# A change to a kernel

A Trainium2 kernel in raw Bass. Each change is traced through the code before it is run; then its result is given, and at the end why.

## The inputs

From the reference program:

~~~python
D_MODEL = 1024
BATCH = 1
SEQ = 256
DEPTH = 4
N_MIXERS = 3
N_RET_LAYERS = (DEPTH + 2) // 3
N_CONV_LAYERS = (DEPTH + 1) // 3
N_ATTN_LAYERS = DEPTH // 3
RET_QK_DIM = 256
RET_HEADS = D_MODEL // RET_QK_DIM
RET_V_DIM = 2 * RET_QK_DIM
RET_CHUNK = 128
RET_ROPE_BASE = 10000.0
RET_QK_WIDTH = RET_HEADS * RET_QK_DIM
RET_V_WIDTH = RET_HEADS * RET_V_DIM
RET_IN_WIDTH = 2 * RET_QK_WIDTH + 2 * RET_V_WIDTH
CONV_WIDTH = 31
CONV_PAD = (CONV_WIDTH - 1) // 2
ATTN_HEAD_DIM = 64
ATTN_HEADS = D_MODEL // ATTN_HEAD_DIM
DILATION_GROUPS = ((128, 1), (512, 4), (2048, 16))
N_ATTN_GROUPS = len(DILATION_GROUPS)
ATTN_IN_WIDTH = N_ATTN_GROUPS * 3 * ATTN_HEADS * ATTN_HEAD_DIM
ROPE_THETA = 500000.0
ROT_DIM = ATTN_HEAD_DIM // 4
FFN_HIDDEN = -(-8 * D_MODEL // (3 * 256)) * 256
RMS_EPS = 1e-6
LN_EPS = 1e-5
MASK_VALUE = -1e30
DEPTH_2 = 2
N_META = 16
EPS = 1e-6
A_HEADS = 4
A_WIDTH = D_MODEL
A_HEAD_DIM = A_WIDTH // A_HEADS
A_CHUNK = 64
B_WIDTH = D_MODEL
B_BLOCKS = 8
def setup_inputs(seed=0):
    out = dict(first_inputs(seed))
    for name, value in second_inputs(seed + 1).items():
        if name != "x":
            out[name + "_2"] = value
    return out
def setup_inputs(seed=0):
    import zlib
    import numpy as np
    out = dict(_drawn_inputs(seed))
    spreads = {}
    factors = {'mlstm_norm_2': 4.501,
     'lru_conv_b_2': 8.0,
     'lru_b_r_2': 200.0,
     'lru_b_i_2': 64.0,
     'c_lambda_2': 8.0,
     'c_subln_2': 20.739,
     'norm_mlp_2': 2.836,
     'lru_w_r_2': 3.277}
    for name, (base, spread) in spreads.items():
        noise = np.random.default_rng([zlib.crc32(name.encode()), seed]).standard_normal(out[name].shape)
        drawn = base * np.exp(spread * noise) if base else spread * noise
        out[name] = __import__('jax').numpy.asarray(drawn.astype(out[name].dtype))
    for name, factor in factors.items():
        out[name] = (out[name] * factor).astype(out[name].dtype)
    return out
~~~

## The kernel

This version passes the check below. Parts that the changes do not touch are left out, as marked.

~~~python
from contextlib import ExitStack
import math
import concourse.bass as bass
from concourse import mybir
import numpy as np
F32 = mybir.dt.float32
F32R = mybir.dt.float32r
ALU = mybir.AluOpType
ACT = mybir.ActivationFunctionType
AX = mybir.AxisListType.X
P = 128
D = 1024
DC = D // P
S1 = 256
META = 16
# ... lines 16 to 18 left out
RET_HEADS, RET_QK, RET_V = 4, 256, 512
# ... lines 20 to 37 left out
SLOTS = 4
SUB = 4
SUBS = 4
SLOT_TILES = 11
class Phase:
    def __init__(self, name, units, tiles=8, upo=1, pairs=False, body=0):
        self.name, self.units, self.tiles, self.upo, self.pairs = name, units, tiles, upo, pairs
        self.outs = units // upo
        self.body = body or max(SLOTS, 2 * upo)
        self.slots = next(n for n in (4, 3) if self.body % n == 0)
        self.sps = -(-tiles // SUB)
        self.subs = next(n for n in (4, 6) if self.body * self.sps % n == 0)
def plan():
    seq = []
    for layer in range(DEPTH):
# ... lines 53 to 64 left out
    loads, split = [0] * SLOTS, [0] * SLOTS
    for ph, after in zip(seq, seq[1:] + [None]):
        ph.out0, ph.pair0, ph.sub0, ph.after = out, pair, sub, after
        ph.chunkwise = ph.name.startswith("ffn_in")
        if after:
            after.before = ph
        ph.loads0, ph.split0 = list(loads), list(split)
# ... lines 72 to 82 left out
    first, second = {}, {}
# ... lines 84 to 87 left out
    half = 8
# ... lines 89 to 135 left out
        return np.ascontiguousarray(np.concatenate(list(parts.values()), 1), dtype=np.float32), where
# ... lines 137 to 150 left out
def build(nc, dram, out, const_at):
    at_a, at_b, at_c = const_at
    phases = plan()
    ph = {x.name: x for x in phases}
    with ExitStack() as ctx:
# ... lines 156 to 162 left out
        w_hi = [sbr(f"weights_hi{s}", [P, SUB, P]) for s in range(SUBS)]
        w_lo = [sbr(f"weights_lo{s}", [P, SUB, P]) for s in range(SUBS)]
# ... lines 165 to 178 left out
        rstd = sb("rstd", [P, S2])
# ... lines 180 to 187 left out
        PS = ctx.enter_context(nc.psum_tensor("acc", [P, 8, 512], F32))
# ... lines 189 to 193 left out
        proj1 = chunks(arena, 0, 48, S1)
        proj1_r = chunks(arena_r, 0, 48, S1)
# ... lines 196 to 203 left out
        part = chunks(arena, 24576, 2, S2)
# ... lines 205 to 214 left out
        ident, mean, ones, swap = const("ident"), const("mean"), const("ones"), const("swap")
# ... lines 216 to 224 left out
        split_ready = sem("split_ready")
        sub_multiplied = sem("sub_multiplied")
# ... lines 227 to 231 left out
        scaled = sem("post_scaled")
        out_evacuated = sem("out_evacuated")
# ... lines 234 to 237 left out
        squares_ready = sem("squares_ready")
        sum_ready = sem("sum_ready")
        rstd_ready = sem("rstd_ready")
# ... lines 241 to 249 left out
        FREE_BANKS, FREE_PAIRS, FREE_SUBS = 4, 2, 4
        def multiplied(phase, units):
            return units * phase.sps + (FREE_SUBS + phase.sub0)
        def evacuated(phase, n=None):
            return FREE_BANKS + phase.out0 + (phase.outs if n is None else n)
# ... lines 255 to 262 left out
        def spread(row, n):
            return row.unsqueeze(1).to_broadcast((row.shape[0], n, row.shape[1]))
# ... lines 265 to 267 left out
        ret_decay = region(arena, 64 * S1, RET_HEADS, 512)
        ret_p = region(arena, 72 * S1, 2, 512)
        ret_exp = region(arena, 72 * S1, 4, 512)
        ret_sq = region(arena, 76 * S1, 4, S1)
        ret_o = region(arena, 80 * S1, 4, S1)
        ret_hi = [proj1_r[:, 32 + n, :] for n in range(16)]
        ret_lo = [proj1_r[:, (2 * (n // 4) + n % 2) + (8 if n % 4 >= 2 else 0), :] for n in range(16)]
# ... lines 275 to 330 left out
        lam_s = chunks(arena, 64 * S2, 1, 2 * C_QK + 8)[:, 0, :]
        neg_lam = small[:, 30:31]
        subln = small[:, 31:32]
# ... lines 334 to 340 stand in the diff
        ab_sem = sems("ab_", "gate_sums log_in log_ready rows_ready floor_in floor_ready turned cols_ready v_turned "
                             "v_ready run_ready shifted w_ready scores_ready p_ready num_ready den_abs h_ready "
                             "squares_ready sum_ready rstd_ready mixed")
# ... lines 344 to 346 left out
        att_rounded, c_scaled, c_rounded = sem("att_rounded"), sem("c_output_scaled"), sem("c_output_rounded")
        c_sem = sems("c_", "lam_in lam_exp rotated roped v_staged v_turned v_ready scores_ready max_ready p_ready "
                           "pd_ready p_turned pt_ready o_ready squares_ready sum_ready rstd_ready mixed")
# ... lines 350 to 355 stand in the diff
        @block.sync
        def _(sp):
# ... lines 358 to 361 left out
            def load(phase, slot, unit):
                n = phase.tiles * P
                sp.dma_start(raw[slot][:, 0:phase.tiles, :].rearrange("p k f -> p (k f)"),
                             dram[phase.name][unit, :, 0:n]).then_inc(weights_loaded[slot], 16)
            for phase in phases:
                for s in range(phase.slots):
                    if phase.split0[s]:
                        sp.wait_ge(split_ready, phase.split0[s])
                    load(phase, s, s)
                with sp.Fori(1, phase.units // phase.slots) as i:
                    for s in range(phase.slots):
                        sp.wait_ge(split_ready, i * (phase.slots * phase.sps) + (phase.sub0 + (s - phase.slots + 1) * phase.sps))
# ... lines 374 to 397 left out
        def _(pe):
            def product(acc, hi, lo, src, first, last):
                src_hi, src_lo = src
                nc.tensor.matmul(acc, hi, src_hi, start=first, stop=False)
                nc.tensor.matmul(acc, hi, src_lo, start=False, stop=False)
                return nc.tensor.matmul(acc, lo, src_hi, start=False, stop=last)
            def multiply(phase, i, u, acc, src, ready=None):
                for k in range(phase.tiles):
                    kk = (u % phase.upo) * phase.tiles + k
                    sub = u * phase.sps + k // SUB
                    if k % SUB == 0:
                        pe.wait_ge(split_ready, i * (phase.body * phase.sps) + (phase.sub0 + sub + 1))
                    if ready:
                        pe.wait_ge(*ready(kk))
                    last = product(acc, w_hi[sub % phase.subs][:, k % SUB, :], w_lo[sub % phase.subs][:, k % SUB, :], src(kk),
# ... lines 413 to 422 stand in the diff
                            if u % 2 == 0:
                                pe.wait_ge(free, i * (body // 2) + (first_free + u // 2))
# ... lines 425 to 433 stand in the diff
                    pe.wait_ge(squares_ready, first + c + 1)
                    nc.tensor.matmul(PS[:, 4, 0:n], mean, sq[:, c % 4, 0:n], start=(c == 0), stop=(c == DC - 1))\
                        .then_inc(square_summed, 1)
            def post_sum(k, n, phase=None):
                chunks_added = DC if phase is None else DC - 1
# ... lines 439 to 443 left out
                last.then_inc(sum_ready, 1)
            def gated_pairs(phase, layer, src, ready):
                first = DC * (2 * layer + 1)
                for c in range(DC):
                    pe.wait_ge(split_ready, phase.sub0 + c + 1)
# ... lines 449 to 452 left out
                    last.then_inc(sub_multiplied, 1)
                def turn(i, again):
                    for u in range(phase.body):
# ... lines 456 to 460 left out
                        if not again and u == 0:
                            pe.wait_ge(square_summed, FREE_SQUARES + first + DC)
                            nc.tensor.matmul(PS[:, 3, 0:S1], mean, square_sum, start=True, stop=True).then_inc(mean_ready, 1)
# ... lines 464 to 502 stand in the diff
                    for u in range(phase.body):
                        g = u // 4
                        if u % 4 == 0:
                            pe.wait_ge(out_evacuated, i * (2 * groups) + (FREE_BANKS + phase.out0 + 2 * g - 2))
                        for s in range(phase.sps):
                            k = (u % 4) * phase.sps + s
                            sub = u * phase.sps + s
                            pe.wait_ge(split_ready, i * (phase.body * phase.sps) + (phase.sub0 + sub + 1))
# ... lines 511 to 513 left out
                            for t in range(2):
                                acc = PS[:, 2 * g + t, :]
# ... lines 516 to 519 left out
                            last.then_inc(sub_multiplied, 1)
            def conv(src, ready):
                C = conv_sem
# ... lines 523 to 553 left out
            def attention(src, ready):
# ... lines 555 to 570 left out
                def scores(i, it):
                    if it == 0:
                        pe.wait_ge(A["roped"], i * 3)
                    tile = slice(it * P, (it + 1) * P)
                    for g, (keys, at) in enumerate(((slice(0, S1), 0), (tile, S1), (tile, S1 + P))):
                        for e in range(2):
                            rows = slice(64 * e, 64 * e + 64)
                            last = nc.tensor.matmul(PS[:, 2 + 2 * it + e, at:at + keys.stop - keys.start],
                                                    att_q[rows, g, tile], att_k[rows, g, keys], start=True, stop=True)
                    last.then_inc(A["scores_ready"], 1)
# ... lines 581 to 774 left out
                                nc.tensor.matmul(PS[:, 5, 0:S2], mean, c_sq, start=True, stop=True).then_inc(A["sum_ready"], 1)
# ... lines 776 to 799 left out
            pe.sem_inc(sub_multiplied, FREE_SUBS)
# ... lines 801 to 804 left out
            def hidden(hi, lo, name):
                return (lambda k: (hi[:, k, :], lo[:, k, :])), (lambda k: (part_lo, hidden0[name] + k + 1))
            for layer in range(DEPTH):
                norm_sum(4 * layer, S1)
                src, ready = normed(2 * layer, S1)
                if layer % 3 == 0:
# ... lines 811 to 820 stand in the diff
                                  lambda k: (conv_sem["split"], k + 1))
                else:
                    attention(src, ready)
                    dense_outputs(ph["att_out"], lambda k: (att_hi[:, k, :], att_lo[:, k, :]), S1,
# ... lines 825 to 853 left out
        def _(act):
            chain = [0]
            def step(ins):
                chain[0] += 1
                ins.then_inc(act_chain, 1)
                act.wait_ge(act_chain, chain[0])
            def split_part(phase, i, u, j):
                slot = u % phase.slots
                n = min(SUB, phase.tiles - j * SUB)
                sub = u * phase.sps + j
                if j == 0:
                    act.wait_ge(weights_loaded[slot], i * (16 * phase.body // phase.slots)
                                + 16 * (phase.loads0[slot] + u // phase.slots + 1))
                act.wait_ge(sub_multiplied, i * (phase.body * phase.sps) + (phase.sub0 + sub + 1))
                nc.scalar.activation(w_hi[sub % phase.subs][:, 0:n, :], raw[slot][:, j * SUB:j * SUB + n, :], ACT.Copy)\
                    .then_inc(hi_ready, 1)
# ... lines 870 to 878 stand in the diff
                for u in range(phase.body):
                    if u + 1 < phase.body:
                        split(phase, turns - 1, u + 1)
                    elif phase.after:
# ... lines 883 to 886 left out
            def wait_unit(phase, i, u):
                act.wait_ge(sub_multiplied, i * (phase.body * phase.sps) + multiplied(phase, u + 1))
            def evacuate(phase, dst, n, func=ACT.Copy):
                def unit(i, u):
                    wait_unit(phase, i, u)
                    nc.scalar.activation(dst[:, i * phase.body + u, 0:n], PS[:, u % SLOTS, 0:n], func).then_inc(out_evacuated, 1)
                stream(phase, unit)
            def evacuate_values(j, phase):
                groups = phase.body // 4
                def unit(i, u):
                    g = u // 4
                    if j == 0 and u % 4 == 1:
                        act.wait_ge(ret_sem["exponent_ready"], 4)
                        nc.scalar.activation(ret_decay[:, i * groups + g, :], ret_exp[:, i * groups + g, :], ACT.Exp)\
                            .then_inc(ret_sem["decay_ready"], 1)
# ... lines 902 to 904 left out
                    act.wait_ge(ret_sem["roped"], 8 * j + 8)
                    for t in range(2):
# ... lines 907 to 927 stand in the diff
                    for u in range(phase.body):
                        if u + 1 < phase.body or not last:
                            split(phase, i, u + 1)
                        elif phase.after:
# ... lines 932 to 941 left out
            def square_h(k, phase, scaled_by=None, number=0):
                per = phase.body // phase.upo
                def unit(i, u):
                    if u % phase.upo < phase.upo - 1:
                        return
                    o = u // phase.upo
                    act.wait_ge(out_evacuated, i * per + evacuated(phase, o + 1))
                    act.wait_ge(y_added, i * per + (FREE_SQUARES - per + DC * post_index(k) + o + 1))
                    nc.scalar.activation(sq[:, o, :], h[:, i * per + o, :], ACT.Square).then_inc(y_squared, 1)
                    if scaled_by:
                        weight, col = scaled_by
                        nc.scalar.activation(xn_hi[S2][:, :, :][:, bass.ds(i * per + o, 1), :].rearrange("p c t -> p (c t)"),
                                             h[:, i * per + o, :], ACT.Copy,
                                             scale=param(weight, col, DC)[:, bass.ds(i * per + o, 1)]).then_inc(xh_ready, 1)
# ... lines 956 to 987 left out
            def gated_pairs(phase, layer):
# ... lines 989 to 991 left out
                def rounded(i, q, slot):
                    act.wait_ge(pair_done, i * 2 + (FREE_PAIRS + phase.pair0 + q + 1))
                    nc.scalar.activation(hid_hi[:, i * 2 + q, :], ffn_part[:, slot, :], ACT.Copy).then_inc(part_hi, 1)
# ... lines 995 to 1006 left out
                turns = phase.units // phase.body
# ... lines 1008 to 1024 left out
                turn(turns - 1, phase.after)
                rounded(turns - 1, 1, 1)
            def decay():
# ... lines 1028 to 1046 stand in the diff
                    q = u // 2
                    if u % 2 == 0:
                        wait_unit(phase, i, u)
                        nc.scalar.activation(silu[:, q, 0:S1], PS[:, u, 0:S1], ACT.Sigmoid,
                                             bias=param("conv_b_in", DC, DC)[:, bass.ds(i * 2 + q, 1)]).then_inc(gate_ready, 1)
# ... lines 1052 to 1058 left out
            def conv():
                C = conv_sem
                act.wait_ge(C["centered"], 1)
                nc.scalar.activation(conv_sq[:, :, :], conv_acc[:, :, :], ACT.Square).then_inc(C["squares_ready"], 1)
# ... lines 1063 to 1066 left out
                for c in range(DC):
                    nc.scalar.activation(conv_mix[:, c, :], conv_sq[:, c, :], ACT.Silu, bias=param("conv_ln_b", c),
                                         scale=param("conv_ln_g", c)).then_inc(C["mixed"], 1)
            def attention():
# ... lines 1071 to 1073 left out
                def exp(i, u):
                    act.wait_ge(A["max_ready"], i * 4 + (u - 3))
                    nc.scalar.activation(att_p[:, u % 2, :], att_s[:, u % 2, :], ACT.Exp, bias=att_max[:, u % 2, 1:2],
                                         scale=0.125, accum_out=att_den[:, u % 2:u % 2 + 1]).then_inc(A["p_ready"], 1)
                def scale_o(i, u):
# ... lines 1079 to 1081 left out
                    nc.scalar.activation(att_o[:, it, e * 64:(e + 1) * 64], PS[:, 7, S1 + u * 64:S1 + (u + 1) * 64], ACT.Copy,
                                         scale=att_rden[:, u % 2:u % 2 + 1]).then_inc(A["o_scaled"], 1)
# ... lines 1084 to 1187 left out
                def unit(i, u):
                    wait_unit(phase, i, u)
                    act.wait_ge(part_ready, i * phase.body + (hidden0[phase.name] - DEPTH * FFN + u + 1))
                    nc.scalar.activation(silu[:, u % 2, :], PS[:, u % SLOTS, 0:S2], ACT.Relu).then_inc(out_evacuated, 1)
# ... lines 1192 to 1254 left out
            for layer in range(DEPTH):
                if layer == 0:
                    step(nc.scalar.activation(lg, param("decay", 0, 16), ACT.Exp))
                    nc.scalar.activation(lg, lg, ACT.Ln, bias=one, scale=-1.0).then_inc(ret_sem["lg_ready"], 1)
# ... lines 1259 to 1262 left out
                if layer % 3 == 0:
                    j = layer // 3
                    evacuate(ph[f"ret_qk{layer}"], proj1, S1)
                    evacuate_values(j, ph[f"ret_v{layer}"])
# ... lines 1267 to 1274 stand in the diff
                    exp_tables()
                    conv()
                    exp_tables()
                    evacuate_y(4 * layer + 1, ph["conv_out"], bias="conv_b_out")
# ... lines 1279 to 1313 left out
        def _(dve):
            chain = [0]
            def step(ins):
                chain[0] += 1
                ins.then_inc(dve_chain, 1)
                dve.wait_ge(dve_chain, chain[0])
            stt = nc.vector.scalar_tensor_tensor
            def split_part(phase, i, u, j):
                slot = u % phase.slots
                n = min(SUB, phase.tiles - j * SUB)
                sub = u * phase.sps + j
                dve.wait_ge(hi_ready, i * (phase.body * phase.sps) + (phase.sub0 + sub + 1))
                nc.vector.tensor_tensor(w_lo[sub % phase.subs][:, 0:n, :], raw[slot][:, j * SUB:j * SUB + n, :],
                                        w_hi[sub % phase.subs][:, 0:n, :].bitcast(F32), ALU.subtract).then_inc(split_ready, 1)
# ... lines 1328 to 1336 stand in the diff
                            unit(i, u)
                for u in range(phase.body):
                    if u + 1 < phase.body:
                        split(phase, turns - 1, u + 1)
# ... lines 1341 to 1346 left out
            def wait_unit(phase, i, u):
                dve.wait_ge(sub_multiplied, i * (phase.body * phase.sps) + multiplied(phase, u + 1))
            def pre_norm(k, number, src, n, weight, col, residues=False):
                dve.wait_ge(rstd_ready, k + 1)
                def rest(c):
                    dve.wait_ge(xh_ready, DC * number + c + 1)
                    nc.vector.tensor_tensor(xn_lo[n][:, c, :], xt[:, c % 4, 0:n], xn_hi[n][:, c, :].bitcast(F32), ALU.subtract)\
                        .then_inc(x_split, 1)
                for c in range(DC):
                    if c >= 4:
                        dve.wait_ge(x_split, DC * number + c - 3)
                    out, value, scale = xt[:, c % 4, 0:n], src[:, c, 0:n], rstd[:, 0:n]
                    if residues:
                        out, value, scale = in_residues(out), by_residue(value), by_residue(scale)
# ... lines 1361 to 1365 left out
            def stream_late(phase, unit):
                turns = phase.units // phase.body
                def turn(i, first, last=False):
                    for u in range(phase.body):
# ... lines 1370 to 1375 left out
                        elif not first:
                            unit(i - 1, phase.body - 1)
                turn(0, True)
                with dve.Fori(1, turns - 1) as i:
# ... lines 1380 to 1386 stand in the diff
                if k >= 16 or k % 4 == 1:
                    step(nc.vector.memset(ssum[:, 0:n], 0.0))
                def output(i, u):
                    if u % phase.upo < phase.upo - 1:
# ... lines 1391 to 1394 left out
                    if unit:
                        unit(i, u)
                    dve.wait_ge(y_squared, i * per + (DC * post_index(k) + o + 1))
                    dve.wait_ge(y_added, i * per + (FREE_SQUARES + DC * post_index(k) + o))
# ... lines 1399 to 1405 stand in the diff
                def scale(c):
                    stt(y[:, c, 0:S1], y[:, c, 0:S1], param("norm_w", col + c), rstd[:, 0:S1], ALU.mult, ALU.mult).then_inc(scaled, 1)
                def rest(c):
                    dve.wait_ge(xh_ready, DC * number + c + 1)
                    stt(xn_lo[S1][:, c, :], x[:, c, :], param("norm_w", col + DC + c), xn_hi[S1][:, c, :].bitcast(F32),
                        ALU.mult, ALU.subtract).then_inc(x_split, 1)
                def add(c):
                    dve.wait_ge(scaled, posts + c + 1)
                    nc.vector.tensor_tensor(x[:, c, :], x[:, c, :], y[:, c, 0:S1], ALU.add).then_inc(x_ready, 1)
                split_part(phase, 0, 1, 1)
                dve.wait_ge(rstd_ready, k + 1)
# ... lines 1417 to 1438 left out
            def add_to_h(k, phase, scaled_by=None, number=0, factor=False):
                banks = SLOTS if phase.upo == 1 else 2
                per = phase.body // phase.upo
                def unit(i, u):
# ... lines 1443 to 1454 left out
                def rest(i, u):
                    o = u // phase.upo
                    m = i * per + o
                    weight, col = scaled_by
                    dve.wait_ge(xh_ready, i * per + (DC * number + o + 1))
                    stt(xn_lo[S2][:, bass.ds(m, 1), :].rearrange("p c t -> p (c t)"), h[:, m, :],
                        param(weight, col, DC)[:, bass.ds(m, 1)],
                        xn_hi[S2][:, bass.ds(m, 1), :].rearrange("p c t -> p (c t)").bitcast(F32), ALU.mult, ALU.subtract)\
                        .then_inc(x_split, 1)
# ... lines 1464 to 1468 left out
            def gated_pairs(phase, layer):
# ... lines 1470 to 1474 left out
                def rest(i, q, slot):
                    m = i * 2 + q
                    dve.wait_ge(part_hi, i * 2 + (FFN * layer + q + 1))
                    nc.vector.tensor_tensor(hid_lo[:, m, :], ffn_part[:, slot, :], hid_hi[:, m, :].bitcast(F32), ALU.subtract)\
                        .then_inc(part_lo, 1)
# ... lines 1480 to 1526 left out
            def square_relu(phase):
                first = hidden0[phase.name]
                def unit(i, u):
                    dve.wait_ge(out_evacuated, i * phase.body + evacuated(phase, u + 1))
                    nc.vector.tensor_tensor(part[:, u % 2, :], silu[:, u % 2, :], silu[:, u % 2, :], ALU.mult).then_inc(part_ready, 1)
                    dve.wait_ge(part_ready, i * phase.body + (first - DEPTH * FFN + u + 3))
                    m = i * phase.body + u
                    split_hidden(mlp_hi[:, m, :], mlp_lo[:, m, :], part[:, u % 2, :], i * phase.body, u, first)
                stream(phase, unit)
            def exponents(j):
                after, before = const("after"), const("before")
# ... lines 1538 to 1546 left out
            def rotate(j, phase):
                R = ret_sem
# ... lines 1549 to 1553 left out
                def begin(m, parity):
# ... lines 1555 to 1559 left out
                def end(m, parity):
                    x1, x2, t = parts(m, parity)
                    nc.vector.tensor_tensor(t[:, 2, :], x2, cos, ALU.mult).then_inc(R["half_rotated"], 1)
                    dve.wait_ge(R["half_rotated"], m * 2 + (16 * j + 2))
                    nc.vector.tensor_tensor(x1, t[:, 0, :], t[:, 1, :], ALU.subtract)
                    nc.vector.tensor_tensor(x2, t[:, 2, :], t[:, 3, :], ALU.add).then_inc(R["roped"], 1)
# ... lines 1566 to 1574 left out
                turns = phase.units // phase.body
                turn(0, True)
                with dve.Fori(1, turns - 1) as i:
                    turn(i, False)
# ... lines 1579 to 1612 stand in the diff
                mine = range(PE_TAPS, CONV_TAPS)
                half = len(mine) // 2
                def product(i, q):
                    u = 2 * q + 1
                    wait_unit(phase, i, u)
                    dve.wait_ge(gate_ready, i * 2 + (phase.pair0 + q + 1))
                    stt(conv_u[:, i * 2 + q, CONV_PAD:CONV_PAD + S1], PS[:, u, 0:S1],
                        param("conv_b_in", 0, DC)[:, bass.ds(i * 2 + q, 1)], silu[:, q, 0:S1], ALU.add, ALU.mult).then_inc(pair_done, 1)
                def taps(m, parity, numbers):
                    dve.wait_ge(pair_done, m + (FREE_PAIRS + phase.pair0 + 1))
                    for n in numbers:
                        w = param("conv_w_dw", 0, DC * CONV_TAPS)[:, bass.ds(m * CONV_TAPS + mine[n], 1)]
                        u = conv_u[:, m, mine[n]:mine[n] + S1]
                        acc = conv_odd[:, parity, :] if n % 2 else conv_acc[:, m, :]
# ... lines 1627 to 1654 left out
                turns = phase.units // phase.body
# ... lines 1656 to 1670 left out
                nc.vector.tensor_tensor(conv_sq, conv_acc, spread(rstd[:, 0:S1], DC), ALU.mult).then_inc(C["scaled"], 1)
# ... lines 1672 to 1794 left out
                def gated(hd):
                    for c in range(2):
                        last = nc.vector.tensor_tensor(ab_hh[:, c, :], ab_den[:, 1, :], PS[:, 3 + c, 0:S2], ALU.mult)
                    step(last)
                    nc.vector.tensor_tensor(ab_hh, ab_hh, proj2[:, 24 + 2 * hd:26 + 2 * hd, :], ALU.mult).then_inc(A["h_ready"], 1)
# ... lines 1800 to 1930 left out
                    nc.vector.tensor_tensor(c_k, c_k, c_t[:, 1, :], ALU.add).then_inc(A["roped"], 1)
# ... lines 1932 to 1999 left out
            def final_norm():
                dve.wait_ge(rstd_ready, 21)
                for c in range(DC):
                    stt(y[:, c, :], h[:, c, :], param("norm_final", c), rstd[:, :], ALU.mult, ALU.mult).then_inc(final_ready, 1)
# ... lines 2004 to 2009 left out
            stt(lam_t[:, 0, :], lam, -1.0, lam, ALU.mult, ALU.min).then_inc(lru_sem["lam_ready"], 1)
            for layer in range(DEPTH):
                j = layer // 3
                if layer == 0:
                    exponents(0)
                    split(phases[0], 0, 0)
                pre_norm(4 * layer, 2 * layer, x, S1, "norm_w", (4 * layer) * DC, layer % 3 == 2)
# ... lines 2017 to 2025 stand in the diff
                else:
                    attention()
                    sum_squares(4 * layer + 1, ph["att_out"], S1)
# ... lines 2029 to 2047 left out
def kernel(**inputs):
# ... lines 2049 to 2053 left out
    def units(w, halves=1):
        k, m = w.shape
        t = k // P // halves
        return np.ascontiguousarray(w.reshape(halves, t, P, m // P, P).transpose(3, 0, 2, 1, 4).reshape(m // P * halves, P, t * P))
    def interleaved(w):
# ... lines 2059 to 2064 stand in the diff
    (const_a, at_a), (const_b, at_b), (const_c, at_c) = constants()
    arrays = {"const_a": const_a, "const_b": const_b, "const_c": const_c}
    arrays["x"] = np.ascontiguousarray(a["x"][0].T.reshape(DC, P, S1).transpose(1, 0, 2))
    arrays["meta"] = np.ascontiguousarray(a["meta_tokens_2"].T.reshape(DC, P, META).transpose(1, 0, 2))
    for layer in range(DEPTH):
        j = layer // 3
        if layer % 3 == 0:
            u = units(a["ret_w_in"][j])
            arrays[f"ret_qk{layer}"] = np.ascontiguousarray(u[:16])
# ... lines 2074 to 2080 stand in the diff
            arrays["conv_out"] = units(a["conv_w_out"][0])
        else:
            u = units(a["attn_w_in"][0]).reshape(3, 3, DC, P, D)
# ... lines 2084 to 2099 left out
    for layer in range(2):
# ... lines 2101 to 2128 left out
~~~

## The check

Each version is built for the chip and then run in the instruction-level simulator with its race detector on. The run must end, and the outputs must be finite and agree with the reference within bounds. A version can fail by a data race, a semaphore race, a deadlock, NaN or inf, wrong values, a read of memory that it has not written, or a refusal by the build. The simulator fills memory that was never written with NaN and refuses most reads of bytes that still belong to an earlier tile. The race detector takes semaphore waits and drains, with what follows from them, as order. Queue order serves between TensorE's matmuls and transposes, except in the row-tile case below; on another engine it does not order a compute instruction's write after an earlier compute instruction's read, whatever the distance. It also counts as data races, when nothing orders them, two engines on one PSUM bank and 32-partition quadrant, reads included; two matmuls from different row tiles of one tiling mode into one bank and quadrant; and two Pool instructions in which different Q7 cores both read or both write the same 16 partitions, the cores being counted from each operand's start partition. A wait on an engine's compute instruction covers its earlier compute instructions. Most reads of SBUF or PSUM bytes last written under another tensor's name are refused, padding included.

## Change 1, to the kernel above

~~~diff
--- before.py
+++ after.py
@@ -334,7 +334,7 @@
         def sems(prefix, names):
             return {n: sem(prefix + n) for n in names.split()}
         ret_sem = sems("ret_", "lg_ready exponent_ready decay_ready half_rotated roped scores_ready p_ready "
-                               "o_ready squares_ready sum_ready rstd_ready gated split")
+                               "o_ready squares_ready squares_added sum_ready rstd_ready gated scaled rounded split")
         conv_sem = sems("conv_", "diag_ready taps_summed tapped folded acc_ready mean_ready centered squares_ready var_ready rstd_ready scaled mixed split")
         att_sem = sems("att_", "rotated roped v_staged v_turned v_ready scores_ready max_ready p_ready den_ready "
                                "p_turned pt_ready o_ready o_scaled o_turned mixed")
@@ -350,6 +350,8 @@
         FREE_SQUARES = 4
         hidden0 = {f"ffn_in{n}": FFN * n for n in range(DEPTH)}
         hidden0.update({f"mlp_in{n}": DEPTH * FFN + MLP * n for n in range(2)})
+        def ret_split(j, k):
+            return 7 * j + (k // 4 + 1 if k < 12 else k - 8)
         def post_index(k):
             return k // 2 if k < 16 else k - 9
         block = ctx.enter_context(nc.Block())
@@ -413,10 +415,10 @@
                                    kk == 0, kk == phase.upo * phase.tiles - 1)
                     if k % SUB == SUB - 1 or k == phase.tiles - 1:
                         last.then_inc(sub_multiplied, 1)
-            def dense(phase, src, n, free, first_free, ready):
+            def dense(phase, src, n, free, first_free, ready, begin=0):
                 body = phase.body
                 banks = SLOTS if phase.upo == 1 else 2
-                with pe.Fori(0, phase.units // body) as i:
+                with pe.Fori(begin, phase.units // body) as i:
                     for u in range(body):
                         o = u // phase.upo
                         if phase.pairs:
@@ -425,9 +427,9 @@
                         elif u % phase.upo == 0:
                             pe.wait_ge(free, i * (body // phase.upo) + (first_free + o))
                         multiply(phase, i, u, PS[:, o % banks, 0:n], src, ready if u < phase.upo else None)
-            def dense_outputs(phase, src, n, ready):
+            def dense_outputs(phase, src, n, ready, begin=0):
                 banks = SLOTS if phase.upo == 1 else 2
-                dense(phase, src, n, out_evacuated, FREE_BANKS + phase.out0 - banks + 1, ready)
+                dense(phase, src, n, out_evacuated, FREE_BANKS + phase.out0 - banks + 1, ready, begin)
             def norm_sum(k, n):
                 first = DC * (k // 2)
                 for c in range(DC):
@@ -464,39 +466,60 @@
                 turn(1, False)
                 with pe.Fori(2, phase.units // phase.body) as i:
                     turn(i, True)
+            def ret_scores(j, hd):
+                pe.wait_ge(ret_sem["roped"], 8 * j + 8)
+                acc = PS[:, 4 + hd % 2, :]
+                for kt in range(2):
+                    for c in range(2):
+                        last = nc.tensor.matmul(acc[:, kt * S1:(kt + 1) * S1],
+                                                proj1[:, 8 + 2 * hd + c, kt * P:(kt + 1) * P], proj1[:, 2 * hd + c, :],
+                                                start=(c == 0), stop=(c == 1))
+                last.then_inc(ret_sem["scores_ready"], 1)
             def retention(j, layer):
-                g_end = evacuated(ph[f"ret_g{layer}"])
                 R = ret_sem
-                pe.wait_ge(R["roped"], 8 * j + 8)
-                pe.wait_ge(out_evacuated, g_end)
-                def scores(hd):
-                    acc = PS[:, 4 + hd % 2, :]
-                    for kt in range(2):
-                        for c in range(2):
-                            last = nc.tensor.matmul(acc[:, kt * S1:(kt + 1) * S1],
-                                                    proj1[:, 8 + 2 * hd + c, kt * P:(kt + 1) * P], proj1[:, 2 * hd + c, :],
-                                                    start=(c == 0), stop=(c == 1))
-                    last.then_inc(R["scores_ready"], 1)
-                scores(0)
-                for hd in range(RET_HEADS):
-                    n = 4 * j + hd
-                    pe.wait_ge(R["p_ready"], n + 1)
-                    if hd >= 2:
-                        pe.wait_ge(R["gated"], n - 1)
+                phase = ph[f"ret_out{layer}"]
+                pe.wait_ge(out_evacuated, evacuated(phase, 0))
+                def weigh(hd, half):
                     first = 6 if hd % 2 == 0 else 2
-                    for e in range(4):
+                    for e in range(2 * half, 2 * half + 2):
                         acc = PS[:, first + e // 2, (e % 2) * S1:(e % 2 + 1) * S1]
                         for kt in range(2):
                             last = nc.tensor.matmul(acc, ret_v[:, kt, hd * RET_V + e * P:hd * RET_V + (e + 1) * P],
                                                     ret_p[:, hd % 2, kt * S1:(kt + 1) * S1], start=(kt == 0), stop=(kt == 1))
-                    last.then_inc(R["o_ready"], 1)
-                    if hd + 1 < RET_HEADS:
-                        scores(hd + 1)
-                    pe.wait_ge(R["squares_ready"], n + 1)
-                    for e in range(4):
-                        last = nc.tensor.matmul(PS[:, hd % 2, 0:S1], mean, ret_sq[:, e, :], start=(e == 0), stop=(e == 3))
+                    if half:
+                        last.then_inc(R["o_ready"], 1)
+                def mean_square(hd):
+                    pe.wait_ge(R["squares_added"], 4 * j + hd + 1)
+                    for e in range(2):
+                        last = nc.tensor.matmul(PS[:, hd % 2, 0:S1], mean, ret_sq[:, e, :], start=(e == 0), stop=(e == 1))
                     last.then_inc(R["sum_ready"], 1)
-                pe.wait_ge(R["gated"], 4 * j + 3)
+                def part_output(sub, o, quarter):
+                    pe.wait_ge(split_ready, phase.sub0 + sub + 1)
+                    for k in range(SUB):
+                        pe.wait_ge(R["split"], ret_split(j, SUB * quarter + k))
+                        last = product(PS[:, 4 + o, 0:S1], w_hi[sub % phase.subs][:, k, :], w_lo[sub % phase.subs][:, k, :],
+                                       (ret_hi[SUB * quarter + k], ret_lo[SUB * quarter + k]),
+                                       quarter == k == 0, quarter == SUB - 1 and k == SUB - 1)
+                    last.then_inc(sub_multiplied, 1)
+                for hd in range(RET_HEADS):
+                    pe.wait_ge(R["p_ready"], 4 * j + hd + 1)
+                    if hd >= 2:
+                        pe.wait_ge(R["gated"], 4 * j + hd - 1)
+                    weigh(hd, 0)
+                    if hd:
+                        mean_square(hd - 1)
+                    weigh(hd, 1)
+                    if hd + 2 < RET_HEADS:
+                        ret_scores(j, hd + 2)
+                part_output(0, 0, 0)
+                part_output(1, 0, 1)
+                mean_square(RET_HEADS - 1)
+                part_output(2, 1, 0)
+                part_output(3, 1, 1)
+                part_output(4, 0, 2)
+                part_output(5, 1, 2)
+                part_output(6, 0, 3)
+                part_output(7, 1, 3)
             def ret_values(phase, src):
                 groups = phase.body // 4
                 with pe.Fori(0, phase.units // phase.body) as i:
@@ -811,10 +834,12 @@
                     j = layer // 3
                     dense_outputs(ph[f"ret_qk{layer}"], src, S1, ready)
                     ret_values(ph[f"ret_v{layer}"], src)
+                    ret_scores(j, 0)
+                    ret_scores(j, 1)
                     dense_outputs(ph[f"ret_g{layer}"], src, S1, ready)
                     retention(j, layer)
                     dense_outputs(ph[f"ret_out{layer}"], lambda k: (ret_hi[k], ret_lo[k]), S1,
-                                  lambda k: (ret_sem["split"], 4 * j + k // 4 + 1))
+                                  lambda k: (ret_sem["split"], ret_split(j, k)), 1)
                 elif layer % 3 == 1:
                     conv(src, ready)
                     dense_outputs(ph["conv_out"], lambda k: (conv_hi[:, k, :], conv_lo[:, k, :]), S1,
@@ -870,9 +895,9 @@
             def split(phase, i, u):
                 for j in range(phase.sps):
                     split_part(phase, i, u, j)
-            def stream(phase, unit):
+            def stream(phase, unit, begin=0):
                 turns = phase.units // phase.body
-                with act.Fori(0, turns - 1) as i:
+                with act.Fori(begin, turns - 1) as i:
                     for u in range(phase.body):
                         split(phase, i, u + 1)
                         unit(i, u)
@@ -907,21 +932,28 @@
                         nc.scalar.activation(ret_v_heads[:, t, i * groups + g, :], PS[:, 2 * g + t, :], ACT.Copy)\
                             .then_inc(out_evacuated, 1)
                 stream(phase, unit)
-            def evacuate_y(k, phase, bias=None):
+            def evacuate_y(k, phase, bias=None, ahead=False):
                 banks = SLOTS if phase.upo == 1 else 2
                 per = phase.body // phase.upo
-                def unit(i, u):
+                def unit(i, u, first_bank=0):
                     if u % phase.upo < phase.upo - 1:
                         return
                     o = u // phase.upo
-                    acc = PS[:, o % banks, 0:S1]
+                    acc = PS[:, first_bank + o % banks, 0:S1]
                     extra = {} if bias is None else {"bias": param(bias, 0, DC)[:, bass.ds(i * per + o, 1)]}
-                    wait_unit(phase, i, u)
+                    if first_bank:
+                        act.wait_ge(sub_multiplied, multiplied(phase, phase.body) + o - 1)
+                    else:
+                        wait_unit(phase, i, u)
                     act.wait_ge(y_added, i * per + (FREE_SQUARES - per + DC * post_index(k) + o + 1))
                     nc.scalar.activation(sq[:, o, 0:S1], acc, ACT.Square, **extra).then_inc(y_squared, 1)
                     nc.scalar.activation(y[:, i * per + o, 0:S1], acc, ACT.Copy if bias is None else ACT.Identity, **extra)\
                         .then_inc(out_evacuated, 1)
-                stream(phase, unit)
+                if ahead:
+                    split(phase, 1, 0)
+                    unit(0, 1, 4)
+                    unit(0, 3, 4)
+                stream(phase, unit, 1 if ahead else 0)
             def stream_late(phase, unit):
                 turns = phase.units // phase.body
                 def turn(i, first, last=False):
@@ -1028,19 +1060,35 @@
                 for hd in range(RET_HEADS):
                     act.wait_ge(ret_sem["exponent_ready"], 4 + hd + 1)
                     nc.scalar.activation(ret_decay[:, hd, :], ret_exp[:, hd, :], ACT.Exp).then_inc(ret_sem["decay_ready"], 1)
-            def retention(j):
+            def retention(j, phase):
                 R = ret_sem
+                def rounded(hd, e=None):
+                    before = 7 * j + hd
+                    act.wait_ge(R["scaled"], before + (e or 0) + 1)
+                    part = slice(0, 4) if e is None else slice(e, e + 1)
+                    nc.scalar.activation(proj1_r[:, 32 + 4 * hd:36 + 4 * hd, :][:, part, :], ret_o[:, part, :], ACT.Copy)\
+                        .then_inc(R["rounded"], 1)
                 for hd in range(RET_HEADS):
                     n = 4 * j + hd
                     first = 6 if hd % 2 == 0 else 2
                     act.wait_ge(R["o_ready"], n + 1)
                     nc.scalar.activation(ret_sq[:, :, :], PS[:, first:first + 2, :].rearrange("p b (e t) -> p (b e) t", t=S1),
                                          ACT.Square).then_inc(R["squares_ready"], 1)
+                    if hd:
+                        rounded(hd - 1)
+                    if hd == 3:
+                        split_part(phase, 0, 2, 0)
                     act.wait_ge(R["sum_ready"], n + 1)
                     step(nc.scalar.activation(lnv[:, 0:S1], PS[:, hd % 2, 0:S1], ACT.Ln, bias=rms_eps, scale=float(D) / RET_V))
-                    if hd >= 1:
-                        act.wait_ge(R["gated"], n)
                     nc.scalar.activation(rstd[:, 0:S1], lnv[:, 0:S1], ACT.Exp, scale=-0.5).then_inc(R["rstd_ready"], 1)
+                    if hd == 1:
+                        split(phase, 0, 1)
+                rounded(3, 0)
+                rounded(3, 1)
+                split_part(phase, 0, 2, 1)
+                rounded(3, 2)
+                rounded(3, 3)
+                split(phase, 0, 3)
             def conv_in(phase):
                 C = conv_sem
                 def unit(i, u):
@@ -1267,8 +1315,8 @@
                     nc.scalar.preload_act_table(ACT.Silu)
                     evacuate(ph[f"ret_g{layer}"], proj1[:, 32:48, :], S1, ACT.Silu)
                     exp_tables()
-                    retention(j)
-                    evacuate_y(4 * layer + 1, ph[f"ret_out{layer}"])
+                    retention(j, ph[f"ret_out{layer}"])
+                    evacuate_y(4 * layer + 1, ph[f"ret_out{layer}"], ahead=True)
                 elif layer % 3 == 1:
                     nc.scalar.preload_act_table(ACT.Sigmoid)
                     conv_in(ph["conv_in"])
@@ -1328,9 +1376,9 @@
             def split(phase, i, u):
                 for j in range(phase.sps):
                     split_part(phase, i, u, j)
-            def stream(phase, unit=None):
+            def stream(phase, unit=None, begin=0):
                 turns = phase.units // phase.body
-                with dve.Fori(0, turns - 1) as i:
+                with dve.Fori(begin, turns - 1) as i:
                     for u in range(phase.body):
                         split(phase, i, u + 1)
                         if unit:
@@ -1380,7 +1428,7 @@
                     turn(i, False)
                 turn(turns - 1, False, True)
                 unit(turns - 1, phase.body - 1)
-            def sum_squares(k, phase, n, unit=None, rest=None, late=False):
+            def sum_squares(k, phase, n, unit=None, rest=None, late=False, ahead=False):
                 per = phase.body // phase.upo
                 if post_index(k):
                     dve.wait_ge(sum_ready, post_index(k))
@@ -1399,7 +1447,15 @@
                     nc.vector.tensor_tensor(ssum[:, 0:n], ssum[:, 0:n], sq[:, o, 0:n], ALU.add).then_inc(y_added, 1)
                     if rest:
                         rest(i, u)
-                (stream_late if late and phase.upo > 1 else stream)(phase, output)
+                if ahead:
+                    split(phase, 1, 0)
+                    output(0, 1)
+                    output(0, 3)
+                    stream(phase, output, 1)
+                elif late and phase.upo > 1:
+                    stream_late(phase, output)
+                else:
+                    stream(phase, output)
             def split_residual(layer, phase):
                 k, number = 4 * layer + 1, 2 * layer + 1
                 posts, col = DC * (2 * layer), (4 * layer + 1) * DC
@@ -1579,34 +1635,67 @@
                 turn(turns - 1, False, phase.after)
                 end(2 * RET_HEADS - 1, 1)
                 dve.wait_ge(R["roped"], 8 * j + 8)
+            def decayed(j, hd):
+                dve.wait_ge(ret_sem["decay_ready"], 4 * j + 4)
+                dve.wait_ge(ret_sem["scores_ready"], 4 * j + hd + 1)
+                stt(ret_p[:, hd % 2, :], PS[:, 4 + hd % 2, :], RET_QK ** -0.5, ret_decay[:, hd, :], ALU.mult, ALU.mult)\
+                    .then_inc(ret_sem["p_ready"], 1)
             def retention(j, layer):
                 R = ret_sem
-                dve.wait_ge(R["decay_ready"], 4 * j + 4)
-                def decayed(hd):
-                    dve.wait_ge(R["scores_ready"], 4 * j + hd + 1)
-                    if hd >= 2:
-                        dve.wait_ge(R["o_ready"], 4 * j + hd - 1)
-                    stt(ret_p[:, hd % 2, :], PS[:, 4 + hd % 2, :], RET_QK ** -0.5, ret_decay[:, hd, :], ALU.mult, ALU.mult)\
-                        .then_inc(R["p_ready"], 1)
-                dve.wait_ge(out_evacuated, evacuated(ph[f"ret_g{layer}"]))
-                decayed(0)
-                for hd in range(RET_HEADS):
-                    if hd + 1 < RET_HEADS:
-                        decayed(hd + 1)
+                phase = ph[f"ret_out{layer}"]
+                first_split = 7 * j
+                def gated(hd):
                     first = 6 if hd % 2 == 0 else 2
+                    dve.wait_ge(R["squares_ready"], 4 * j + hd + 1)
+                    g = proj1[:, 32 + 4 * hd:36 + 4 * hd, :]
+                    nc.vector.tensor_tensor(g, g, PS[:, first:first + 2, :].rearrange("p b (e t) -> p (b e) t", t=S1), ALU.mult)\
+                        .then_inc(R["gated"], 1)
+                def added(hd):
+                    dve.wait_ge(R["squares_ready"], 4 * j + hd + 1)
+                    nc.vector.tensor_tensor(ret_sq[:, 0:2, :], ret_sq[:, 0:2, :], ret_sq[:, 2:4, :], ALU.add)\
+                        .then_inc(R["squares_added"], 1)
+                def scale(hd, e=None):
+                    part = slice(0, 4) if e is None else slice(e, e + 1)
+                    dve.wait_ge(R["gated"], 4 * j + hd + 1)
                     dve.wait_ge(R["rstd_ready"], 4 * j + hd + 1)
-                    g = proj1[:, 32 + 4 * hd:36 + 4 * hd, :]
-                    step(nc.vector.tensor_tensor(g, g, spread(rstd[:, 0:S1], 4), ALU.mult))
-                    nc.vector.tensor_tensor(ret_o, g, PS[:, first:first + 2, :].rearrange("p b (e t) -> p (b e) t", t=S1), ALU.mult)\
-                        .then_inc(R["gated"], 1)
-                    dve.wait_ge(R["gated"], 4 * j + hd + 1)
-                    hi = proj1_r[:, 32 + 4 * hd:36 + 4 * hd, :]
-                    step(nc.vector.tensor_copy(hi, ret_o))
+                    nc.vector.tensor_tensor(ret_o[:, part, :], proj1[:, 32 + 4 * hd:36 + 4 * hd, :][:, part, :],
+                                            spread(rstd[:, 0:S1], part.stop - part.start), ALU.mult).then_inc(R["scaled"], 1)
+                def rest(hd, e):
+                    lo = proj1_r[:, 8 * (e // 2) + 2 * hd + e % 2, :]
+                    return nc.vector.tensor_tensor(lo, ret_o[:, e, :], proj1_r[:, 32 + 4 * hd + e, :].bitcast(F32), ALU.subtract)
+                def rest_of_head(hd):
+                    dve.wait_ge(R["rounded"], first_split + hd + 1)
                     for n in range(2):
                         last = nc.vector.tensor_tensor(proj1_r[:, 8 * n + 2 * hd:8 * n + 2 * hd + 2, :], ret_o[:, 2 * n:2 * n + 2, :],
-                                                       hi[:, 2 * n:2 * n + 2, :].bitcast(F32), ALU.subtract)
+                                                       proj1_r[:, 32 + 4 * hd + 2 * n:34 + 4 * hd + 2 * n, :].bitcast(F32), ALU.subtract)
                     last.then_inc(R["split"], 1)
-                    dve.wait_ge(R["split"], 4 * j + hd + 1)
+                    dve.wait_ge(R["split"], first_split + hd + 1)
+                def rest_of_chunk(e):
+                    dve.wait_ge(R["rounded"], first_split + 3 + e + 1)
+                    rest(3, e).then_inc(R["split"], 1)
+                dve.wait_ge(out_evacuated, evacuated(phase, 0))
+                for hd in range(RET_HEADS):
+                    added(hd)
+                    gated(hd)
+                    if hd + 2 < RET_HEADS:
+                        decayed(j, hd + 2)
+                    if hd:
+                        rest_of_head(hd - 1)
+                    if hd < 3:
+                        scale(hd)
+                    if hd == 1:
+                        split(phase, 0, 1)
+                split_part(phase, 0, 2, 0)
+                scale(3, 0)
+                scale(3, 1)
+                rest_of_chunk(0)
+                split_part(phase, 0, 2, 1)
+                scale(3, 2)
+                rest_of_chunk(1)
+                scale(3, 3)
+                rest_of_chunk(2)
+                rest_of_chunk(3)
+                split(phase, 0, 3)
             def conv():
                 C = conv_sem
                 phase = ph["conv_in"]
@@ -2017,9 +2106,11 @@
                 if layer % 3 == 0:
                     rotate(j, ph[f"ret_qk{layer}"])
                     stream(ph[f"ret_v{layer}"])
+                    decayed(j, 0)
+                    decayed(j, 1)
                     stream(ph[f"ret_g{layer}"])
                     retention(j, layer)
-                    sum_squares(4 * layer + 1, ph[f"ret_out{layer}"], S1)
+                    sum_squares(4 * layer + 1, ph[f"ret_out{layer}"], S1, ahead=True)
                 elif layer % 3 == 1:
                     conv()
                     sum_squares(4 * layer + 1, ph["conv_out"], S1)
@@ -2059,6 +2150,11 @@
         u = units(w)
         n = u.shape[0] // 2
         return np.ascontiguousarray(np.stack([u[:n], u[n:]], 1).reshape(u.shape))
+    def by_heads(u):
+        quarters = u[:4].reshape(2, 2, P, 2, 4 * P).transpose(0, 1, 3, 2, 4).reshape(2, 4, P, 4 * P)
+        pairs = [(quarters[0, 0], quarters[0, 1]), (quarters[1, 0], quarters[1, 1]),
+                 (quarters[0, 2], quarters[1, 2]), (quarters[0, 3], quarters[1, 3])]
+        return np.concatenate([np.stack([np.concatenate(p, 1) for p in pairs]), u[4:]])
     def chunkwise(u):
         first = u[:4].reshape(4, P, DC, P).transpose(2, 1, 0, 3).reshape(4, 2, P, 4 * P)
         return np.concatenate([first.transpose(0, 2, 1, 3).reshape(4, P, DC * P), u[4:]])
@@ -2074,7 +2170,7 @@
             values = a["ret_w_in"][j][:, 2 * D:2 * D + RET_HEADS * RET_V].reshape(DC // 2, 2, P, RET_HEADS, RET_V)
             arrays[f"ret_v{layer}"] = np.ascontiguousarray(values.transpose(3, 0, 2, 1, 4).reshape(16, P, D))
             arrays[f"ret_g{layer}"] = np.ascontiguousarray(u[32:])
-            arrays[f"ret_out{layer}"] = units(a["ret_w_out"][j], 2)
+            arrays[f"ret_out{layer}"] = by_heads(units(a["ret_w_out"][j], 2))
         elif layer % 3 == 1:
             w = a["conv_w_in"][0]
             arrays["conv_in"] = interleaved(np.concatenate([w[:, D:], w[:, :D]], 1))
~~~

### Trace

1. Hunks in order.
- Semaphores `squares_added`, `scaled`, `rounded`; new helper `ret_split`.
- `dense`, `dense_outputs` and both `stream`s gain `begin`.
- PE: `ret_scores` (banks 4, 5) for heads 0 and 1 moves before `ret_g`. `weigh` uses banks 6/7 or 2/3, `mean_square` banks 0/1, `part_output` banks 4/5 for subs 0..7; the dense loop starts at 1.
- ACT: `evacuate_y(ahead)`. `retention` now rounds `ret_o` into `proj1_r[32..47]` and splits units 1..3 early.
- DVE: `decayed(0)`, `decayed(1)` before `ret_g`; in-place gating, squares added in place, per-chunk split; `sum_squares(ahead)`.
- Host: `by_heads` reorders the first four units of `ret_out`.

2. Early scores. `ret_scores` waits `roped` at 8j+8, so q and k are final. Does bank 4 still hold the pre-norm sum? `rotate` follows `pre_norm` on DVE, which waited for `rstd_ready`, so ACT has read bank 4. Could `ret_v` still use banks 4/5? Its accumulators are `PS[:, 2 * g + t, :]`. The body of `ret_v` is left out, but the free wait `FREE_BANKS + phase.out0 + 2 * g - 2` is a two-group ring, and `i * groups + g` over four heads fits body 8, groups 2: banks 0..3. The printed lines show no overlap.

3. Early `ret_p`. It lies at 72*S1..76*S1, over `ret_exp` (72..80). `decayed` waits `decay_ready` 4j+4, so ACT has finished all reads of `ret_exp`. The silu phase writes `proj1[32:48]`, not this region. For j=0 the exponentials come inside `evacuate_values`, before the silu phase. For j=1 the call to `decay()` is left out; nothing printed puts it behind the silu phase. DVE waiting here does not block `ret_v`, whose splits are already issued.

4. PE loop, j=0.
- hd=0: `p_ready` 1, `weigh` both halves, `o_ready` 1, `scores(2)` into bank 4. `decayed(0)` has read that bank by `p_ready` 1.
- hd=1: `p_ready` 2, first half into bank 2, `mean_square(0)` waits `squares_added` 1, second half into bank 3, `o_ready` 2, `scores(3)` into bank 5.
- hd=2: `p_ready` 3, `gated` 1. This frees banks 6/7, since `gated(0)` itself waited for ACT's square.
- hd=3: `p_ready` 4, `gated` 2, banks 2/3.

All silu banks are free because `retention` first waits `evacuated(phase, 0)`. `mean_square(2)` reuses bank 0: `squares_added` 3 depends on ACT's Square(2), which follows Ln(0).

5. Does Square(hd+1) overwrite `ret_sq` under a read? PE puts `mean_square(hd)` before the `o_ready` increment of hd+1, and ACT also waited `sum_ready`. DVE's `added(hd)` precedes that matmul by `squares_added`. `decayed(hd+2)` rewrites `ret_p[hd % 2]` after `squares_ready` hd+1, hence after `o_ready` hd+1. Both close.

6. The old ACT wait on `gated` before writing `rstd` is gone. Is `rstd` overwritten while DVE reads? `rounded(hd - 1)` waits `scaled` before Ln and Exp of hd, and the DVE read of `rstd` makes that increment. The same chain orders Ln's write of `lnv` after the earlier Exp's read: Exp, `rstd_ready`, scale, `scaled`, ACT wait.

7. Counts. `scaled`, `rounded` and `split` each advance 3 for heads 0..2 and 4 for head 3, so 7 per layer. `rounded(3, e)` waits 7j+4+e. `rest_of_chunk(e)` waits 7j+4+e. `ret_split(j, 12)`=7j+4 and `ret_split(j, 15)`=7j+7. All agree.

8. `ret_o` and `proj1`. `scale(hd)` follows `rest_of_head(hd - 1)`, which waits `rounded` and then its own `split`; both readers of `ret_o` are finished. `scale(3, e)` touches separate chunks. `scale` reads `proj1[32+4hd..]` under the arena name; only after `scaled` does ACT write the same chunk as `proj1_r`, and later reads use `proj1_r`. The residue chunks 2hd, 2hd+1, 8+2hd, 9+2hd are that head's q and k, whose scores were consumed before by `decayed(hd)`. `rest(3, e)` writes 6, 7, 14, 15, equal to `ret_lo[12..15]`.

9. Can the interleaved splits deadlock? Taking two outputs of eight tiles per half, body is 4, `sps` 2, `subs` 4. Units 0 (end of `ret_g`) and 1 fill subs 0..3; sub 3 needs only the completion of earlier phases. ACT at hd=3 splits sub 4, needing `part_output(0)`. PE runs that before `mean_square(3)`, needing `split` 7j+1, already made by DVE at hd=1. ACT needs sum 4 only after this. `part_output(1)` needs 7j+2, given by `rest_of_head(1)` at hd=2. `mean_square(3)` needs `squares_added` 4, which DVE gives before `rest_of_head(2)`. Then DVE waits for sub 4's high part, already issued by ACT before its sum wait.
ACT rounds chunks 0 and 1 and splits sub 5 (needs part 1). DVE scales 0 and 1, does residue 0, splits sub 5, then scales 2, so `rounded(3, 2)` is fed. Subs 6 and 7 need parts 2 and 3, whose inputs exist. No cycle.

10. Is the accumulation broken by splitting? Bank 4 receives quarters 0,1,2,3 by subs 0,1,4,6; bank 5 by subs 2,3,5,7. `quarter == k == 0` starts each once. By the Trainium skill, `first_mm` clears bits only within its bank, so starting bank 5 leaves bank 4's sum alone. Before the start, `p_ready` 3 and 4 showed that DVE had read both banks.

11. Host layout. `units(w, 2)` orders output*2+half. `by_heads` makes `quarters[out, quarter]` of 4 tiles. Pairs (o0q0,o0q1), (o1q0,o1q1), (o0q2,o1q2), (o0q3,o1q3) give subs 0..7 exactly as `part_output` uses them. The remaining 12 units are unchanged.

12. Hand-over to the loop. ACT `split(phase, 1, 0)` needs 5 and 6 multiplied subs, then `unit(0, 1, 4)` waits `multiplied(phase, 4) - 1`, seven subs: part 6 is the last of bank 4. `unit(0, 3, 4)` waits all eight for bank 5. PE at i=1, o=0 waits `out_evacuated` for `FREE_BANKS`+out0+1, at o=1 `FREE_BANKS`+out0+2, and ACT evacuates after Ln(2) and Ln(3) read banks 0/1. The streams start at 1 with unit (1,0) already split. DVE does the same, with outputs (0,1) and (0,3). Load counts keep unit order 0,1,2,3,4, so slots stay consistent.

13. Values and operands. Gating before multiplying by `rstd` is the same product; adding squares pairwise before two mean matmuls keeps the sum, and `scale=float(D) / RET_V` is unchanged. ACT reads and writes SBUF or reads PSUM; each DVE instruction has at most one PSUM tensor input. No new tensor is allocated.

14. Every suspicion above closes. The riskiest new access is the early reuse of banks 4/5, first by scores before `ret_g` and later by partial outputs; `roped`, `p_ready` 3/4 and the `2 * g + t` ring close it. What remains are the omitted body of `ret_v` and the place of `decay()`. A pass is the forecast.

Verdict before the run: it passes the check (chance of passing: 87 in 100).

### Result

The version passed the check. It also gave the right result on a Trainium2 chip.

## Why change 1 passed

A near version failed with a data race:

~~~text
PsumBankConflict: PSUM bank conflict (core 0): Activation READ(acc) and the earlier DVE READ(acc) both use PSUM bank 6, partitions 0-31, and nothing orders them: the earlier instruction is DVE instruction #174 and engine Activation is only synchronized with DVE instructions through #171.
Prior Instruction I-15909 : DVE TensorTensor wait:S[ret_o_ready]>=1 out=[dt.float32@arena_49_set+8192:[[25376, 128], [1, 1024]]] in=[dt.float32@arena_49_set+8192:[[25376, 128], [1, 1024]], dt.float32@acc_set+3072:[[4096, 128], [1, 1024]]] op=AluOpType.mult  update:S[ret_gated]++1
[cut]
~~~

From that version to this one:

~~~diff
--- before.py
+++ after.py
@@ -506,5 +506,4 @@
                     if hd >= 2:
                         pe.wait_ge(R["gated"], 4 * j + hd - 1)
-                        pe.wait_ge(R["squares_ready"], 4 * j + hd - 1)
                     weigh(hd, 0)
                     if hd:
@@ -1648,5 +1647,5 @@
                 def gated(hd):
                     first = 6 if hd % 2 == 0 else 2
-                    dve.wait_ge(R["o_ready"], 4 * j + hd + 1)
+                    dve.wait_ge(R["squares_ready"], 4 * j + hd + 1)
                     g = proj1[:, 32 + 4 * hd:36 + 4 * hd, :]
                     nc.vector.tensor_tensor(g, g, PS[:, first:first + 2, :].rearrange("p b (e t) -> p (b e) t", t=S1), ALU.mult)\
@@ -1664,10 +1663,10 @@
                 def rest(hd, e):
                     lo = proj1_r[:, 8 * (e // 2) + 2 * hd + e % 2, :]
-                    return nc.vector.tensor_tensor(lo, ret_o[:, e, :], proj1[:, 32 + 4 * hd + e, :], ALU.subtract)
+                    return nc.vector.tensor_tensor(lo, ret_o[:, e, :], proj1_r[:, 32 + 4 * hd + e, :].bitcast(F32), ALU.subtract)
                 def rest_of_head(hd):
                     dve.wait_ge(R["rounded"], first_split + hd + 1)
                     for n in range(2):
                         last = nc.vector.tensor_tensor(proj1_r[:, 8 * n + 2 * hd:8 * n + 2 * hd + 2, :], ret_o[:, 2 * n:2 * n + 2, :],
-                                                       proj1[:, 32 + 4 * hd + 2 * n:34 + 4 * hd + 2 * n, :], ALU.subtract)
+                                                       proj1_r[:, 32 + 4 * hd + 2 * n:34 + 4 * hd + 2 * n, :].bitcast(F32), ALU.subtract)
                     last.then_inc(R["split"], 1)
                     dve.wait_ge(R["split"], first_split + hd + 1)
@@ -1677,6 +1676,6 @@
                 dve.wait_ge(out_evacuated, evacuated(phase, 0))
                 for hd in range(RET_HEADS):
+                    added(hd)
                     gated(hd)
-                    added(hd)
                     if hd + 2 < RET_HEADS:
                         decayed(j, hd + 2)
~~~

The easiest place to break is the new early gating. In `retention`, ACT's `Square` reads `PS[:, first:first + 2, :]`, and DVE's `gated(hd)` reads the same two banks. For hd=0 that is banks 6 and 7. The passing version orders them: `gated` waits `R["squares_ready"], 4 * j + hd + 1`, which that `Square` increments.

The near version waited only `o_ready`. Its message shows the DVE multiply with `wait:S[ret_o_ready]>=1`, reading acc+3072 (6*512, bank 6), writing arena+8192 (32*256, `proj1` chunk 32) and updating `ret_gated`. The Activation read is not printed in full; it is likely the `Square` of head 0, which waits on the same `o_ready`.

The rule is in the message and the PSUM page: two engines on one bank and quadrant must be ordered, reads included. The old kernel was protected by `rstd_ready`: its PSUM multiply came after `Exp`, hence after `Square`.

The same wait lets PE reuse the banks on `gated` alone at hd>=2, since `gated` now implies the square is finished. That explains the removed PE wait on `squares_ready`. No chip result of the near version is shown.

The trace in hindsight. The forecast was right. Step 4 comes nearest to the deciding line: "`gated(0)` itself waited for ACT's square". It uses this only to free banks 6/7 for PE and never asks about the ACT and DVE reads of one bank, the pair that failed nearby. Steps 13 and 14 pass over it too, and step 14 ranks banks 4/5 as riskiest. Steps 5 to 12 recount correctly, including 7 per layer and subs 0,1,4,6 for bank 4.

Step 2 rests on the left-out `ret_v` body and an assumed body of 8; step 3 on the unprinted call to `decay()`. The pass settles both doubts for the simulator, as far as races and values go.

To carry over. When a change moves a PSUM read earlier by dropping a dependence on a statistic, check that its new wait still comes after the other engine's read of the same bank, since both may be released by the same matmul semaphore.
